# Two-layer step: gated delta and linear attention heads, then state-space heads

A Trainium2 kernel in Tile, and a series of changes to it. Each change is traced through the code, then its result is given.

The kernel takes 512 prompt tokens and 8 single-step samples through two layers: delta-rule and gated-linear-attention heads first, then 16 pairs of state-space heads in four groups. Projections run on the tensor engine as three products of split weights and activations, and the prompt is worked in four chunks of 128 tokens whose states are carried from chunk to chunk. The scalar and vector engines evacuate PSUM and, with the pool engine, apply convolutions, gates, decays and norms, while `nc.sync` DMAs move weights, states and DRAM scratch. Every tile from `sb` or `bank` belongs to a tag with a fixed number of slots (`BUFS`, `PBUFS`); tracked reads and writes order the engines, and a slot passes on once its tile's last access is done. The sample columns 512 to 519 ride along with the prompt and are finished by separate sample code, part of it in `after_gdn` and `after_ssd`.

## The inputs

The reference program's inputs, by name, type and shape:

~~~text
x_prompt: float32 [1, 512, 1024]
x_sample: float32 [8, 1, 1024]
state_gdn_conv: float32 [1, 8, 3, 3072]
state_gdn: float32 [1, 8, 8, 128, 128]
state_gla: float32 [1, 8, 4, 128, 256]
state_ssd_conv: float32 [1, 8, 3, 3072]
state_ssd: float32 [1, 8, 32, 64, 128]
e_pre_g: float32 [1, 1024]
e_post_g: float32 [1, 1024]
e_w_in: float32 [1, 1024, 7200]
e_conv_w: float32 [1, 4, 3072]
e_conv_b: float32 [1, 3072]
gdn_a_log: float32 [1, 8]
gdn_dt_bias: float32 [1, 8]
gdn_norm_g: float32 [1, 128]
gla_w_lr: float32 [1, 16, 512]
gla_b_lr: float32 [1, 512]
gla_norm_g: float32 [1, 256]
e_w_out: float32 [1, 2048, 1024]
o_pre_g: float32 [1, 1024]
o_post_g: float32 [1, 1024]
o_w_in: float32 [1, 1024, 5152]
ssd_conv_w: float32 [1, 4, 3072]
ssd_conv_b: float32 [1, 3072]
ssd_dt_bias: float32 [1, 32]
ssd_a_log: float32 [1, 32]
ssd_d: float32 [1, 32]
ssd_norm_g: float32 [1, 2048]
o_w_out: float32 [1, 2048, 1024]
~~~

## The kernel

This version passes the check below. Parts that the changes do not touch are left out, as marked.

~~~python
from contextlib import ExitStack
import concourse.bass as bass
import concourse.tile as tile
from concourse import mybir
from concourse._compat import with_exitstack
from concourse.masks import make_identity
F32 = mybir.dt.float32
F32R = mybir.dt.float32r
BF16 = mybir.dt.bfloat16
U8 = mybir.dt.uint8
AF = mybir.ActivationFunctionType
ALU = mybir.AluOpType
MULT, ADD, SUB, MIN, MAX, POW = ALU.mult, ALU.add, ALU.subtract, ALU.min, ALU.max, ALU.pow
P = 128
D = 1024
NK = D // P
TP = 512
NS = 8
T = TP + NS
HALF = (slice(0, 256), slice(256, T))
GROUPS = ((0, 1), (2, 3, 4))
C = 128
NC = TP // C
EPS = 1e-6
GH = 8
LH = 4
SH = 32
SG = 4
E_K, E_V, E_GG, E_B, E_A = 1024, 2048, 3072, 4096, 4104
E_LQ, E_LK, E_LV, E_LG, E_LR = 4112, 4624, 5136, 6160, 7184
O_X, O_B, O_C, O_DT = 2048, 4096, 4608, 5120
DKS = float(128 ** -0.5)
POOL_SPLIT = ((0, 8), (5, 8), (3, 8), (0, 8))
NXR = 2
PSET = ()
HEADN = 2
HEADT = ("dec", 2)
BG = 10
WARM = 17
AT = (2, 4, 6, 6, 7)
WEN = "dp"
STAGE = ("st", 4)
FINE = 0
SLOW = (3, 4)
SQD = ((0, 0), (1, 0), (2, 0), (3, 0))
SHARE = ((0, 0),(1,0), (2, 0), (3, 0), (4, 0)), ((0, 0), (2, 0))
LAST = (5, {7: ("dec", 2), 6: ("st",), 5: ("mix",)}), (4, {7: ("dec", 2), 6: ("st",)})
ALIAS = {}
@with_exitstack
def kernel_body(
# ... lines 51 to 77 left out
    ssd_a_log: bass.AP,
    ssd_d: bass.AP,
    ssd_norm_g: bass.AP,
    o_w_out: bass.AP,
# ... lines 82 to 91 left out
    ssd_conv_s: bass.AP,
    ssd_s: bass.AP,
):
    nc = tc.nc
    act, dve, pool, pe = nc.scalar, nc.vector, nc.gpsimd, nc.tensor
    dma = nc.sync.dma_start
    cst = ctx.enter_context(tc.tile_pool(name="cst", bufs=1))
    wrk = ctx.enter_context(tc.tile_pool(name="wrk", bufs=1))
    drm = ctx.enter_context(tc.tile_pool(name="drm", bufs=1, space=bass.MemoryType.DRAM))
    psm = ctx.enter_context(tc.tile_pool(name="psm", bufs=1, space=bass.MemoryType.PSUM))
    BUFS = {
        "raw": 2, "w": 5, "ua": 16, "ub": 16, "kq": 8, "ap": 8, "vg": 8, "f1": 4, "pre": 3, "inv": 4, "ch": 5, "of": 4, "dec": 5, "hp": 1, "tail": 1, "kqg": 2, "sg": 2,
        "st": 2, "sb": 1, "smc": 6, "smp": 4, "sms": 9, "jk": 1, "c5": 4, "c2": 1, "jd": 1, "nss": 1, "nrs": 1, "ors": 3, "smt": 1, "s1": 3, "u1": 2, "s2": 2, "sp": 1, "row": 2,
    }
    PBUFS = {"pj": 2, "po": 2, "pr": 2, "px": 1, "ps": 1}
    uid = [0]
    def sb(shape, dt=F32, tag="f1"):
        uid[0] += 1
        return wrk.tile(shape, dt, name=f"{tag}_{uid[0]}", tag=tag, bufs=BUFS[tag])
    def const(shape, name, dt=F32):
        return cst.tile(shape, dt, name=name)
    def bank(tag):
        uid[0] += 1
        tag = ALIAS.get(tag, tag)
        return psm.tile([P, 512], F32, name=f"{tag}_{uid[0]}", tag=tag, bufs=PBUFS[tag])
    def scratch(shape, name):
        return drm.tile(shape, F32, name=name)
    def c4(ap):
        return ap.rearrange("p (c t) -> p c t", c=NC)
    def bc3(ap, n):
        return ap.unsqueeze(2).to_broadcast([ap.shape[0], ap.shape[1], n])
    def tt(eng, out, a, b, op):
        eng.tensor_tensor(out, a, b, op=op)
    def stt(out, a, s, b, op0, op1):
        dve.scalar_tensor_tensor(out, a, s, b, op0=op0, op1=op1)
    def chunk(c):
        return slice(c * C, (c + 1) * C)
    def chunk_sums(out, src):
        for c in range(NC):
            dve.tensor_tensor_scan(out[:, chunk(c)], ones[0:src.shape[0], :], src[:, chunk(c)], 0.0, op0=MULT, op1=ADD)
    def load_rows(main, extra, tags, between=None):
        rows = []
        for i in range(NC + 1):
            if i == 2 and between:
                between()
            src = main[i * P:(i + 1) * P, :] if i < NC else extra
            rows.append([])
            for q in range(2):
                xt = sb([P, TP], tag=tags[2 * i + q])[0:src.shape[0], :]
                dma(xt, src[:, q * TP:(q + 1) * TP])
                rows[i].append(xt)
        return rows
    def load_w(w, row0, col0):
        raw = sb([P, NK, P], tag="raw")
        dma(raw, w[row0:row0 + D, col0:col0 + P].rearrange("(k p) c -> p k c", p=P))
        return raw
    def xblock(rows, i, k):
        return rows[i][k // 4][:, (k % 4) * P:(k % 4 + 1) * P]
# ... lines 150 to 164 left out
    def early():
        dma(grow, e_pre_g[0].rearrange("(t f) -> t f", f=P))
        first.append(load_w(e_w_in[0], 0, E_K))
# ... lines 168 to 189 left out
    def load_wk(w, ks, col0):
        raw = sb([P, NK, P], tag="raw")
        for h in range(2):
            src = w[ks[4 * h] * P:(ks[4 * h] + 4) * P, col0:col0 + P]
            dma(raw[:, 4 * h:4 * h + 4], src.rearrange("(k p) c -> p k c", p=P))
        return raw
# ... lines 196 to 201 left out
    PJ = ["pj", "pj"]
    def split_w(raw, tag="w", parts=1, fine=None):
        out = []
        for r in range(parts):
# ... lines 206 to 223 left out
    def project_half(wts, rhs, b):
        ps = bank(PJ[npj[0] % len(PJ)])[:, 0:HALF[b].stop - HALF[b].start]
        npj[0] += 1
        for k in range(NK):
            uh, ul = rhs[k]
            wh, wl = wts[k]
            pe.matmul(ps, wh, uh[b], start=(k == 0), stop=False)
            pe.matmul(ps, wh, ul[b], start=False, stop=False)
            i0 = pe.matmul(ps, wl, uh[b], start=False, stop=(k == NK - 1))
        lastmm[:] = [i0.ins]
        return ps
    def project(wts, rhs):
        return [project_half(wts, rhs, b) for b in range(2)]
    def split_tile(tag):
        if tag == "u":
            return sb([P, 256], F32R, tag="ua"), sb([P, T - 256], F32R, tag="ub")
        t = sb([P, T], F32R, tag=tag)
        return t[:, HALF[0]], t[:, HALF[1]]
    def tick():
        for _ in range(BG):
            if bg and next(bg[0], None) is None:
                bg.pop(0)
    def drain():
        while bg:
            if next(bg[0], None) is None:
                bg.pop(0)
    def proj(w, col0, rhs, row0=0):
        tick()
        return project(split_w(load_w(w, row0, col0)), rhs)
    def hsl(ap, b):
        return ap[:, HALF[b]]
    def rsqrt_cols(out, ssum, scale, eps):
        pool.tensor_scalar(out, ssum, scale, eps, op0=MULT, op1=ADD)
        return pool.tensor_tensor(out, out, nhalf[0:out.shape[0], 0:out.shape[1]], op=POW)
    def norm_turn(rows, out, gain, tags, shared=False):
        ss = sb([P, NC + 1, 2], tag="nss")
        rs = sb([P, NC + 1], tag="nrs")
# ... lines 261 to 303 left out
    WE = {"pp": (pool, pool), "dp": (dve, pool), "dd": (dve, dve), "pd": (pool, dve)}[WEN]
# ... lines 305 to 318 left out
    for j, n in ((2, nv), (0, 120), (1, 120)):
        pe.transpose(vps[:, j * P:j * P + n], vrow[j][0:n, :], ident[0:n, 0:n])
    vcol = const([P, nv], "vcol")
    act.activation(vcol, vps[:, 2 * P:2 * P + nv], AF.Copy)
    vhalf = const([P, nv], "vhalf")
    act.activation(vhalf, vps[:, 2 * P:2 * P + nv], AF.Copy, scale=0.5)
    cvw = [const([P, 120], f"cvw{j}") for j in range(2)]
    for j in range(2):
        act.activation(cvw[j], vps[:, j * P:j * P + 120], AF.Copy, scale=0.5)
    start.close()
    def vec(nm, i=0, half=False):
        t = vhalf if half else vcol
        return t[:, voff[nm] + i:voff[nm] + i + 1]
    last1 = const([P, P], "last1")
    pool.memset(last1, 0.0)
    pool.affine_select(last1, last1, pattern=[[0, P]], compare_op=ALU.not_equal, fill=1.0,
                       base=-(P - 1), channel_multiplier=1)
    tri1 = const([P, P], "tri1")
    pool.memset(tri1, 1.0)
    pool.affine_select(tri1, tri1, pattern=[[1, P]], compare_op=ALU.is_ge, fill=0.0,
                       base=0, channel_multiplier=-1)
    tri = tri1.unsqueeze(1).to_broadcast([P, NC, P])
    tri8 = const([P, P], "tri8", U8)
    with tc.issue_after(norms[-1].ins):
        pool.tensor_copy(tri8, tri1)
    gsc = const([P, 4], "gsc")
    pool.memset(gsc, 0.0)
    dma(gsc[32:40, 0:1], gdn_dt_bias.rearrange("o h -> h o"))
    dma(gsc[32:40, 1:2], gdn_a_log.rearrange("o h -> h o"))
    dma(gsc[0:32, 2:3], ssd_dt_bias.rearrange("o h -> h o"))
    dma(gsc[0:32, 3:4], ssd_a_log.rearrange("o h -> h o"))
    dcol = const([P, 16], "dcol")
    for hh in range(2):
        dma(dcol[hh * 64:(hh + 1) * 64, :],
            ssd_d[0].rearrange("(j two) -> two j", two=2)[hh:hh + 1, :].to_broadcast([64, 16]))
    def conv_history(state, cw, name):
        hp = sb([P, 24, NS], tag="hp")
        for g in range(3):
            rows = sb([24, D], tag="st")
            dma(rows, state[0, :, :, g * D:(g + 1) * D].rearrange("b i f -> (b i) f"))
            ps = bank("ps")
            for t in range(8):
                pe.transpose(ps[:, t * 24:(t + 1) * 24], rows[:, t * P:(t + 1) * P], ident[0:24, 0:24])
            pv = ps[:, 0:192].rearrange("p (t b i) -> p t b i", t=8, b=NS)
            dst = hp[:, g * 8:(g + 1) * 8, :]
            tmp = sb([P, 8, NS], tag="sms")
            for i in range(3):
                w = bc3(cw[:, i * 24 + g * 8:i * 24 + (g + 1) * 8], NS)
                if i == 0:
                    tt(dve, dst, pv[:, :, :, 0], w, MULT)
                else:
                    tt(dve, tmp, pv[:, :, :, i], w, MULT)
                    tt(dve, dst, dst, tmp, ADD)
        return hp
    def conv(halves, j, cw, hp, tail, dst):
# ... lines 374 to 376 left out
        for b in range(2) if halves else ():
            act.activation(hsl(xr[:, 3:3 + T], b), halves[b], AF.Copy)
        act.activation(a, xr[:, 3:3 + T], AF.Identity, scale=cw[:, 72 + j:73 + j], bias=cw[:, 96 + j:97 + j])
        pool.tensor_copy(tail[:, :, j], xr[:, TP:TP + 11])
        for i in range(3):
            stt(a[:, 0:TP], xr[:, i:i + TP], cw[:, i * 24 + j:i * 24 + j + 1], a[:, 0:TP], MULT, ADD)
        tt(dve, a[:, TP:T], a[:, TP:T], hp[:, j, :], ADD)
        th = sb([P, T], tag="f1")
        act.activation(th, a, AF.Tanh)
        stt(dst, th, 1.0, a, ADD, MULT)
    def conv_states(tail, hist, out_p, out_s):
        dma(out_s[0, :, 0:2, :], hist[0, :, 1:3, :])
        for c0, n in ((0, 3), (3, 4), (7, 4)):
            ps = bank("ps")
            pe.transpose(ps[0:n * 24, 0:P], tail[:, c0:c0 + n].rearrange("p c t -> p (c t)"), ident)
            rows = sb([n * 24, P], tag="row")
            act.activation(rows, ps[0:n * 24, 0:P], AF.Copy)
            if c0 == 0:
                dma(out_p[0, 0].rearrange("c (t f) -> (c t) f", f=P), rows)
            else:
                for c in range(n):
                    dma(out_s[0, c0 - 3 + c, 2, :].rearrange("(t f) -> t f", f=P), rows[c * 24:(c + 1) * 24, :])
    def gate(halves, g=None):
        g = g or sb([P, T], tag="vg")
        th = sb([P, T], tag="f1")
        for b in range(2) if halves else ():
            act.activation(hsl(g, b), halves[b], AF.Copy)
        act.activation(th, g, AF.Tanh, scale=0.5)
        stt(g, th, 1.0, g, ADD, MULT)
        return g
    def conv_gate(w, cols, rhs, j, cw, hp, tail, dst, last):
        if not last:
            conv(proj(w, cols[0], rhs), j, cw, hp, tail, dst)
            return gate(proj(w, cols[1], rhs))
        tick()
        wts = [split_w(load_w(w, 0, c)) for c in cols]
        into = xrs[xri[0] % NXR][:, 3:3 + T], sb([P, T], tag="vg")
        for b in range(2):
            for i in range(2):
                ph = project_half(wts[i], rhs, b)
                act.activation(hsl(into[i], b), ph, AF.Copy)
        conv(None, j, cw, hp, tail, dst)
        return gate(None, into[1])
    def log_sigmoid(z_, tag):
        e_ = sb([P, T], tag=tag)
        w_ = sb([P, T], tag=tag)
        stt(e_, z_, -1.0, z_, MULT, MIN)
        act.activation(e_, e_, AF.Exp)
        dve.tensor_scalar(w_, e_, 1.0, None, op0=ADD)
        stt(e_, w_, -1.0, e_, ADD, SUB)
        act.activation(w_, w_, AF.Ln)
        tt(pool, w_, w_, e_, SUB)
        stt(z_, z_, 0.0, w_, MIN, SUB)
# ... lines 430 to 530 left out
    def gdn_qk(h):
        kq[h] = sb([P, T], tag="kq"), sb([P, T], tag="kq")
        for m, col in ((0, E_K), (1, 0)):
            conv(proj(e_w_in[0], col + h * P, u0) if h + m else None, (8 if m == 0 else 0) + h, cvw[0], hpe, taile, kq[h][m])
            pool.tensor_copy(skq[:, h, :, m], kq[h][m][:, TP:T])
        gdn_matrices(h)
# ... lines 537 to 592 left out
    def gdn_chain(heads):
        kds, vss, pos, sos, ss = [], [], [], [], [None] * len(heads)
        for h, vT, g in heads:
            ps = bank("pr")
            for c in range(NC):
                pe.transpose(ps[:, chunk(c)], kq[h][0][:, chunk(c)], ident)
            kds.append(sb([P, NC, C], tag="ch"))
            tt(dve, kds[-1], c4(ps), bc3(kdc[:, :, h], C), MULT)
            ps = bank("pr")
            for c in range(NC):
                pe.transpose(ps[:, chunk(c)], vT[:, chunk(c)], ident)
            vss.append(sb([P, NC, C], tag="ch"))
            tt(dve, vss[-1], c4(ps), bc3(sqk[:, :, h], C), MULT)
            pos.append(bank("po"))
            sos.append(sb([P, NC], tag="smc"))
        for c in range(NC):
            cs = chunk(c)
            if c:
                for i, (h, vT, g) in enumerate(heads):
                    pk = bank("pr")
                    pe.matmul(pk[:, 0:C], kq[h][0][:, cs], ss[i], start=True, stop=True)
                    stt(vss[i][:, c, :], pk[:, 0:C], neg[:, c, h:h + 1], vss[i][:, c, :], MULT, ADD)
            us = []
            for i, (h, vT, g) in enumerate(heads):
                pu = bank("pr")
                pe.matmul(pu[:, 0:C], am[h][0][:, c, :], vss[i][:, c, :], start=True, stop=True)
                us.append(sb([P, C], tag="u1"))
                act.activation(us[i], pu[:, 0:C], AF.Copy, scale=ccol[:, c, h:h + 1])
            for i, (h, vT, g) in enumerate(heads):
                pd = bank("pr")
                pe.matmul(pd[:, 0:C], kds[i][:, c, :], us[i], start=True, stop=True)
                sn = sb([P, C], tag="s1")
                if c:
                    stt(sn, ss[i], glast[:, c, h:h + 1], pd[:, 0:C], MULT, ADD)
                    pe.matmul(pos[i][:, cs], kq[h][1][:, cs], ss[i], start=True, stop=False)
                else:
                    dve.tensor_copy(sn, pd[:, 0:C])
                pe.matmul(pos[i][:, cs], am[h][1][:, c, :], us[i], start=(c == 0), stop=True)
                ss[i] = sn
                junk = sb([P, 256], BF16, tag="jk")[:, 0:C]
                act.activation(junk, pos[i][:, cs], AF.Square, accum_out=sos[i][:, c:c + 1])
        for i, (h, vT, g) in enumerate(heads):
            dma(gdn_p[0, 0, h], ss[i])
            r = sb([P, NC], tag="smc")
            stt(r, sos[i], 1.0 / 128.0, oeps[:, :, h], MULT, ADD)
            tt(pool, r, r, nhalf[:, 0:NC], POW)
            on = sb([P, NC, C], tag="ch")
            tt(dve, on, c4(pos[i]), bc3(r, C), MULT)
            pt = bank("pr")
            for c in range(NC):
                pe.transpose(pt[:, chunk(c)], on[:, c, :], ident)
            of = sb([P, T], tag="of")
            stt(of[:, 0:TP], pt, vec("gdng", 0, True), g[:, 0:TP], MULT, MULT)
            if h < 6:
                dma(odr[h], of[:, 0:TP])
            else:
                kept[h] = of
# ... lines 650 to 743 left out
    def gla_head(h, dec):
# ... lines 745 to 747 left out
        for s in range(2):
# ... lines 749 to 754 left out
            for c in range(NC):
                pe.transpose(ps[:, chunk(c)], v_[:, chunk(c)], ident)
            vk = sb([P, NC, C], tag="ch")
            act.activation(vk, c4(ps), AF.Copy)
            vtok.append(vk)
        q_ = sb([P, T], tag="kqg")
        k_ = sb([P, T], tag="kqg")
        hv = proj(e_w_in[0], E_LQ + h * P, u0)
        for b in range(2):
            act.activation(hsl(q_, b), hv[b], AF.Copy, scale=DKS)
        tt(dve, q_, q_, e1, MULT)
        hv = proj(e_w_in[0], E_LK + h * P, u0)
        for b in range(2):
            act.activation(hsl(k_, b), hv[b], AF.Copy)
        tt(dve, k_, k_, e2, MULT)
        pool.tensor_copy(sg[:, 0], q_[:, TP:T])
        pool.tensor_copy(sg[:, 1], k_[:, TP:T])
        ps = bank("pr")
        for c in range(NC):
            pe.transpose(ps[:, chunk(c)], k_[:, chunk(c)], ident)
        kt = sb([P, NC, C], tag="ch")
        act.activation(kt, c4(ps), AF.Copy)
        ps = bank("pr")
        for c in range(NC):
            pe.matmul(ps[:, chunk(c)], k_[:, chunk(c)], q_[:, chunk(c)], start=True, stop=True)
        pm = sb([P, NC, C], tag="ch")
        pool.memset(pm, 0.0)
        dve.copy_predicated(pm, tri8.unsqueeze(1).to_broadcast([P, NC, P]), c4(ps))
        so = sb([P, NC], tag="smc")
        s_ = None
        pos = []
        for c in range(NC):
            cs = chunk(c)
            if c % 2 == 0:
                pos.append(bank("po"))
            po = pos[-1][:, (c % 2) * 256:(c % 2) * 256 + 256]
            if c:
                sp = sb([P, 256], tag="sp")
                pool.tensor_scalar(sp, s_, em[:, c:c + 1], 0.0, op0=MULT, op1=ADD)
            pd = bank("pr")
            for s in range(2):
                es = slice(s * P, (s + 1) * P)
                pe.matmul(pd[:, es], kt[:, c, :], vtok[s][:, c, :], start=True, stop=True)
            sn = sb([P, 256], tag="s2")
            act.activation(sn, pd[:, 0:256], AF.Copy, scale=el[:, c:c + 1])
            if c:
                stt(sn, s_, al[:, c:c + 1], sn, MULT, ADD)
            for s in range(2):
                es = slice(s * P, (s + 1) * P)
                pe.matmul(po[:, es], pm[:, c, :], vtok[s][:, c, :], start=True, stop=(c == 0))
                if c:
                    pe.matmul(po[:, es], q_[:, cs], sp[:, es], start=False, stop=True)
            s_ = sn
            junk = sb([P, 256], BF16, tag="jk")
            act.activation(junk, po, AF.Square, accum_out=so[:, c:c + 1])
        dma(gla_p[0, 0, h], s_)
        r = sb([P, NC], tag="smc")
        rsqrt_cols(r, so, 1.0 / 256.0, EPS)
        on = [sb([P, NC, C], tag="ch") for _ in range(2)]
        for g in range(2):
            for s in range(2):
                tt(dve, on[s][:, 2 * g:2 * g + 2, :], pos[g].rearrange("p (c s e) -> p c s e", c=2, s=2)[:, :, s, :],
                   bc3(r[:, 2 * g:2 * g + 2], C), MULT)
        for s in range(2):
            g = gate(proj(e_w_in[0], E_LG + h * 256 + s * P, u0))
            pool.tensor_copy(sg[:, 4 + s], g[:, TP:T])
            pt = bank("pr")
            for c in range(NC):
                pe.transpose(pt[:, chunk(c)], on[s][:, c, :], ident)
            of = sb([P, T], tag="of")[:, 0:TP]
            stt(of, pt, vec("glag", s, True), g[:, 0:TP], MULT, MULT)
            dma(odr[8 + 2 * h + s], of)
        ps = bank("ps")
        for s in range(2):
            pe.transpose(ps[0:NS, s * P:(s + 1) * P], sg[:, 2 + s], ident)
        vr = sb([NS, 256], tag="row")
        act.activation(vr, ps[0:NS, 0:256], AF.Copy)
        vd = scratch([NS, 256], f"vd{h}")
        dma(vd, vr)
        pq = bank("ps")
        for hb in range(2):
            b0 = hb * 4
            st = sb([P, 4, 256], tag="st")
            dma(st, state_gla[0, b0:b0 + 4, h].rearrange("b d e -> d b e"))
            vb = sb([P, 4, 256], tag="sb")
            dma(vb, vd[b0:b0 + 4].unsqueeze(0).to_broadcast([P, 4, 256]))
            for b in range(4):
                act.activation(st[:, b, :], st[:, b, :], AF.Copy, scale=las[:, b0 + b:b0 + b + 1])
                stt(st[:, b, :], vb[:, b, :], sg[:, 1, b0 + b:b0 + b + 1], st[:, b, :], MULT, ADD)
                pe.matmul(pq[b * 32:b * 32 + 32, hb * 256:hb * 256 + 256],
                          sg[:, 0, b0 + b:b0 + b + 1].to_broadcast([P, 32]), st[:, b, :], start=True, stop=True)
            dma(gla_s[0, b0:b0 + 4, h].rearrange("b d e -> d b e"), st)
        os_ = sb([P, 2, NS], tag="sms")
        rows = sb([P, TP], tag="sb")
        act.activation(rows, pq, AF.Copy)
        pq = bank("ps")
        for r in range(4):
            pe.transpose(pq[:, r * P:(r + 1) * P], rows[:, r * P:(r + 1) * P], ident)
        act.activation(os_.rearrange("p s (r b) -> p r s b", r=2), pq.rearrange("p (r s b x) -> p r s b x", r=2, s=2, x=32)[:, :, :, :, 0], AF.Copy)
        sq = sb([P, 2, NS], tag="sms")
        tt(pool, sq, os_, os_, MULT)
        ps = bank("ps")
        for s in range(2):
            pe.matmul(ps[:, 0:NS], ones, sq[:, s, :], start=(s == 0), stop=(s == 1))
        rr = sb([P, NS], tag="sms")
        dve.tensor_scalar(rr, ps[:, 0:NS], 1.0 / 256.0, EPS, op0=MULT, op1=ADD)
        tt(pool, rr, rr, nhalf[:, 0:NS], POW)
        for s in range(2):
            tt(pool, os_[:, s, :], os_[:, s, :], rr, MULT)
            stt(osm[:, 8 + 2 * h + s], os_[:, s, :], vec("glag", s, True), sg[:, 4 + s], MULT, MULT)
    def gdn_pair(h0):
        heads = []
        for h in (h0, h0 + 1):
            vT = sb([P, T], tag="vg")
            g = conv_gate(e_w_in[0], (E_V + h * P, E_GG + h * P), u0, 16 + h, cvw[0], hpe, taile, vT, h == GH - 1)
            pool.tensor_copy(svg[:, 0, h], vT[:, TP:T])
            pool.tensor_copy(svg[:, 1, h], g[:, TP:T])
            heads.append((h, vT, g))
        gdn_chain(heads)
    def gdn_front(w):
        for h in range(4 * w, 4 * w + 4):
            if h == 4 * w + 2:
                dec = gla_decay(2 * w)
            gdn_qk(h)
        bg.append(gdn_blocks(4 * w))
        gla_head(2 * w, dec)
        drain()
    gdn_front(0)
# ... lines 883 to 896 left out
    lastsp = []
    def load_rhs(dr, smp, ks, tags, stage, m):
        rhs = [(split_tile(tags[j][0]), split_tile(tags[j][1])) for j in range(NK)]
        for b in range(2):
            n = HALF[b].stop - HALF[b].start
            for j in range(0, NK, m):
                k = ks[j]
                if k in kept:
                    for i in range(m) if b else ():
                        pool.tensor_copy(kept[k + i][:, TP:T], smp[:, k + i, :])
                    xs = [hsl(kept[k + i], b) for i in range(m)]
                else:
# ... lines 909 to 920 left out
        return rhs
    def out_project(w, dr, smp, ks, gname, rtags, ptags, mid, add, ltags, share, last, done):
        late, lates = last
        part = []
# ... lines 925 to 938 left out
        def column_sums(ps, at, src, b):
            for c in GROUPS[b]:
                n = P if c < NC else NS
                pe.matmul(ps[0:n, at + c:at + c + 1], src[:, c * P:c * P + n], ones[:, 0:1], start=True, stop=True)
        def parts_of(b):
            return ((P, slice(2 * b, 2 * b + 2)), (NS, slice(NC, NC + 1)))[0:1 + b]
# ... lines 945 to 992 left out
    def next_layer(b, rows, low):
        for c in GROUPS[b]:
            n = P if c < NC else NS
            nrm[c][0] = low[c]
            for q in range(2):
                dma(hdr[c * P:c * P + n, q * TP:(q + 1) * TP], rows[c][q])
        turn(b, rows)
    RT = ["pre"] * 3 + ["inv"] * 4 + ["of"] * 3
    nrm = [[None, None] for c in range(NC + 1)]
    turns = []
    def turn(b, rows):
        if not turns:
            for c in range(NC + 1):
                n = P if c < NC else NS
                nrm[c][1] = sb([P, TP], tag="ap")[0:n, :]
            turns.append(norm_turn(rows, nrm, lambda k: vec("opre", k), ["u"] * (NK - 1) + ["smt"]))
        turns[0][1](b)
    hpo = []
    def after_gdn():
        gdn_samples(4)
        conv_states(taile, state_gdn_conv, gdn_conv_p, gdn_conv_s)
        hpo.append(conv_history(state_ssd_conv, cvw[1], "hpo"))
# ... lines 1015 to 1029 left out
    for b in range(2):
        for i in range(3):
            ph = project_half(wts[i], u1, b)
            if i == 0:
                dve.tensor_scalar(hsl(z2, b), ph, gsc[:, 2:3], -1.0, op0=ADD, op1=MULT)
# ... lines 1035 to 1037 left out
    sd = sb([P, T], tag="ch")
    ea1 = const([P, 1], "ea1")
    with tc.issue_after(i1.ins):
        act.activation(ea1, gsc[:, 3:4], AF.Exp)
    pool.memset(sd, 0.0)
    dve.tensor_scalar(sd[0:32, :], z2[0:32, :], -1.0, None, op0=MULT)
    dve.tensor_scalar(za[0:32, :], z2[0:32, :], ea1[0:32, :], None, op0=MULT)
    chunk_sums(sd[32:64, 0:TP], za[0:32, 0:TP])
    act.activation(sd[32:64, TP:T], za[0:32, TP:T], AF.Exp)
    ldr = scratch([SH, TP], "ldr")
    dma(ldr, sd[32:64, 0:TP])
    s2d = scratch([2, 2, 16, NS], "s2d")
    for m in range(2):
        for hh in range(2):
            dma(s2d[hh, m], sd[m * 32 + hh:m * 32 + 32:2, TP:T])
    lay1 = sb([P, TP], tag="c2")
    sc2 = lay1[:, 256:512].rearrange("p (m j b) -> p m j b", m=2, j=16)
    for hh in range(2):
        dma(sc2[hh * 64:(hh + 1) * 64], s2d[hh].unsqueeze(0).to_broadcast([64, 2, 16, NS]))
    ps = bank("pr")
    for c in range(NC):
        pe.transpose(ps[:, chunk(c)], sd[:, chunk(c)], ident)
    dtl = lay1[:, 0:256].rearrange("p (c h) -> p c h", c=NC)
    act.activation(dtl, c4(ps)[:, :, 0:64], AF.Copy)
    lamc = dtl[:, :, 32:64]
    ps = bank("pr")
    pe.matmul(ps[:, 0:256], last1, dtl.rearrange("p c h -> p (c h)"), start=True, stop=True)
    pv = ps[:, 0:256].rearrange("p (c h) -> p c h", c=NC)[:, :, 32:64]
    slast = sb([P, NC, SH], tag="c5")
    xdc = sb([P, NC, SH], tag="c5")
    act.activation(slast, pv, AF.Exp)
    tt(dve, xdc, pv, lamc, SUB)
    act.activation(xdc, xdc, AF.Exp)
    tailo = sb([P, 11, 24], tag="tail")
    ysm = sb([P, 16, NS], tag="c5")
    zsm = sb([P, 16, NS], tag="c5")
    def sample_norm(g):
        gs = slice(4 * g - 4, 4 * g + 4)
        tt(pool, ysm[:, gs], ysm[:, gs], zsm[:, gs], MULT)
        sq = sb([P, 2, 4, NS], tag="sms")
        yv = ysm[:, gs].rearrange("p (g j) b -> p g j b", g=2)
        tt(pool, sq, yv, yv, MULT)
        sr = sb([P, 2, NS], tag="sms")
        dve.reduce_sum(sr, sq.rearrange("p g j b -> p g b j"), axis=mybir.AxisListType.X)
        ps = bank("ps")
        pe.matmul(ps[:, 0:16], ones, sr.rearrange("p g b -> p (g b)"), start=True, stop=True)
        rr = sb([P, 16], tag="sms")
        dve.tensor_scalar(rr, ps[:, 0:16], 0.25 / 512.0, EPS, op0=MULT, op1=ADD)
        tt(pool, rr, rr, nhalf[:, 0:16], POW)
        for i in range(2):
            for j in range(4):
                pr = 4 * (g - 1 + i) + j
                stt(ysm[:, pr], ysm[:, pr], vec("ssdg", pr, True), rr[:, i * NS:(i + 1) * NS], MULT, MULT)
    left = []
    def ssd_group(g):
        bcm = [sb([P, T], tag="kq") for _ in range(2)]
        for m, col in ((0, O_B), (1, O_C)):
            conv(proj(o_w_in[0], col + g * P, u1) if g else None, 16 + 4 * m + g, cvw[1], hpo, tailo, bcm[m])
        b_, c_ = bcm
        ps = bank("pr")
        for c in range(NC):
            pe.transpose(ps[:, chunk(c)], b_[:, chunk(c)], ident)
        btk = sb([P, NC, C], tag="kqg")
        act.activation(btk, c4(ps), AF.Copy)
        ps = bank("po")
        for c in range(NC):
            pe.matmul(ps[:, chunk(c)], b_[:, chunk(c)], c_[:, chunk(c)], start=True, stop=True)
        cbm = sb([P, NC, C], tag="kqg")
        tt(dve, cbm, c4(ps), tri, MULT)
        ps = bank("ps")
        for m in range(2):
            pe.transpose(ps[0:NS, m * P:(m + 1) * P], bcm[m][:, TP:T], ident)
        br = sb([NS, 256], tag="row")
        act.activation(br, ps[0:NS, 0:256], AF.Copy)
        bd = scratch([2, NS, P], f"bd{g}")
        for m in range(2):
            dma(bd[m], br[:, m * P:(m + 1) * P])
        bcb = [[sb([P, 4, P], tag="inv") for _ in range(2)] for _ in range(2)]
        for m in range(2):
            for q in range(2):
                dma(bcb[m][q], bd[m:m + 1, 4 * q:4 * q + 4].to_broadcast([P, 4, P]))
        def samples(j, x_):
            pr = 4 * g + j
            h0 = 2 * pr
            st = sb([P, NS, P], tag="st")
            dma(st, state_ssd[0, :, h0:h0 + 2].rearrange("b h p n -> (h p) b n"))
            xds = sb([P, NS], tag="sms")
            tt(pool, xds, x_[:, TP:T], sc2[:, 0, pr, :], MULT)
            tmp = sb([P, NS, P], tag="sb")
            for q in range(2):
                tt(pool, tmp[:, 4 * q:4 * q + 4], bcb[0][q], bc3(xds[:, 4 * q:4 * q + 4], P), MULT)
            for b in range(NS):
                act.activation(st[:, b], st[:, b], AF.Copy, scale=sc2[:, 1, pr, b:b + 1])
            tt(dve, st, st, tmp, ADD)
            dma(ssd_s[0, :, h0:h0 + 2].rearrange("b h p n -> (h p) b n"), st)
            ys = sb([P, NS], tag="sms")
            for q in range(2):
                tt(pool, tmp[:, 4 * q:4 * q + 4], bcb[1][q], st[:, 4 * q:4 * q + 4], MULT)
            dve.reduce_sum(ys, tmp, axis=mybir.AxisListType.X)
            stt(ysm[:, pr], x_[:, TP:T], dcol[:, pr:pr + 1], ys, MULT, ADD)
        yt, xd, gts = [], [], []
        for j in range(4):
            pr = 4 * g + j
            h0 = 2 * pr
            x_ = sb([P, T], tag="kq")
            gt = conv_gate(o_w_in[0], (O_X + pr * P, pr * P), u1, pr, cvw[1], hpo, tailo, x_, pr == 15)
            pool.tensor_copy(zsm[:, pr], gt[:, TP:T])
            gts.append(gt)
            ps = bank("pr")
            for c in range(NC):
                pe.transpose(ps[:, chunk(c)], x_[:, chunk(c)], ident)
            sh = [P, NC, 2, 64]
            xdt = sb([P, NC, 2, 64], tag="ch")
            px = ps.rearrange("p (c h e) -> p c h e", c=NC, h=2)
            na = 4 if j == 3 else 0
            for c in range(na):
                for hh in range(2):
                    act.activation(xdt[:, c, hh], px[:, c, hh], AF.Copy, scale=dtl[:, c, h0 + hh:h0 + hh + 1])
            if na < NC:
                tt(dve, xdt[:, na:], px[:, na:], dtl[:, na:, h0:h0 + 2].unsqueeze(3).to_broadcast([P, NC - na, 2, 64]), MULT)
            xd.append(sb([P, NC, P], tag="ap"))
            tt(pool, xd[j].rearrange("p c (h e) -> p c h e", h=2), xdt,
               xdc[:, :, h0:h0 + 2].unsqueeze(3).to_broadcast(sh), MULT)
            po = bank("po")
            for hh in range(2):
                h = h0 + hh
                rb = sb([P, TP], tag="dec")
                dma(rb, ldr[h:h + 1, :].to_broadcast([P, TP]))
                for c in range(NC):
                    act.activation(rb[:, chunk(c)], rb[:, chunk(c)], AF.Relu, scale=-1.0, bias=lamc[:, c, h:h + 1])
                act.activation(rb, rb, AF.Exp, scale=-1.0)
                tt(dve, c4(rb), c4(rb), cbm, MULT)
                for c in range(NC):
                    pe.matmul(po[hh * 64:hh * 64 + 64, chunk(c)], xdt[:, c, hh, :], rb[:, chunk(c)], start=True, stop=True)
            yt.append(sb([P, T], tag="of"))
            y = yt[j][:, 0:TP]
            stt(y, x_[:, 0:TP], dcol[:, pr:pr + 1], po, MULT, ADD)
            if g < SG - 1:
                samples(j, x_)
            else:
                left.append(lambda j=j, x_=x_: samples(j, x_))
        hs = []
        s_ = None
        h0 = 8 * g
        for c in range(NC):
            ps = bank("pr")
# ... lines 1184 to 1186 left out
            if c:
                sh = [P, 8, 64]
                tt(pool, sn.rearrange("p (h e) -> p h e", h=8), s_.rearrange("p (h e) -> p h e", h=8),
                   slast[:, c, h0:h0 + 8].unsqueeze(2).to_broadcast(sh), MULT)
                tt(dve, sn, sn, ps, ADD)
            else:
                act.activation(sn, ps, AF.Copy)
            s_ = sn
            hs.append(sn)
        ps = bank("pr")
        for j in range(4):
            pe.transpose(ps[:, j * P:(j + 1) * P], s_[:, j * P:(j + 1) * P], ident)
        so = sb([P, 4, P], tag="ch")
        act.activation(so, ps.rearrange("p (j n) -> p j n", j=4), AF.Copy)
        dma(ssd_p[0, 0, h0:h0 + 8].rearrange("(j h) p n -> (h p) j n", h=2), so)
        acc = sb([P, TP], tag="ch")
        for j in range(4):
            pr = 4 * g + j
            y = yt[j][:, 0:TP]
            gt = gts[j]
            el = sb([P, TP], tag="pre")
            for hh in range(2):
                dma(el[hh * 64:hh * 64 + 64, :], ldr[2 * pr + hh:2 * pr + hh + 1, :].to_broadcast([64, TP]))
            act.activation(el, el, AF.Exp)
            pi = bank("po")
            for c in range(1, NC):
                pe.matmul(pi[:, chunk(c)], hs[c - 1][:, j * P:(j + 1) * P], c_[:, chunk(c)], start=True, stop=True)
            tt(dve, el[:, C:TP], pi[:, C:TP], el[:, C:TP], MULT)
            tt(dve, y[:, C:TP], y[:, C:TP], el[:, C:TP], ADD)
            tt(pool if j == 3 else dve, y, y, gt[:, 0:TP], MULT)
            if j == 0:
                act.activation(acc, y, AF.Square)
            else:
                sq = sb([P, TP], tag="ch")
                act.activation(sq, y, AF.Square)
                tt(pool, acc, acc, sq, ADD)
        ps = bank("ps")
        for c in range(NC):
            pe.matmul(ps[:, c:c + 1], acc[:, chunk(c)], ones[:, 0:1], start=True, stop=True)
        rc = sb([P, NC], tag="smc")
        dve.tensor_scalar(rc, ps[:, 0:NC], 0.25 / 512.0, EPS, op0=MULT, op1=ADD)
        tt(pool, rc, rc, nhalf[:, 0:NC], POW)
        dg = sb([P, NC, C], tag="dec")
        tt(dve, dg, ident.unsqueeze(1).to_broadcast([P, NC, C]), bc3(rc, C), MULT)
        rs = bank("ps")
        for c in range(NC):
            pe.matmul(rs[:, chunk(c)], ones, dg[:, c, :], start=True, stop=True)
        for j in range(4):
            y = yt[j][:, 0:TP]
            stt(y, y, vec("ssdg", 4 * g + j, True), rs, MULT, MULT)
            if g < SG - 1:
                dma(ydr[4 * g + j], y)
            else:
                kept[4 * g + j] = yt[j]
        if g % 2 == 1:
            if g < SG - 1:
                sample_norm(g)
            else:
                left.append(lambda: sample_norm(g))
    ydr = scratch([16, P, TP], "ydr")
    for g in range(SG):
        ssd_group(g)
    def after_ssd():
        for f in left:
            f()
        conv_states(tailo, state_ssd_conv, ssd_conv_p, ssd_conv_s)
    def finish(b, rows, low):
        for c in GROUPS[b]:
            dst = y_prompt[0, c * P:(c + 1) * P, :] if c < NC else y_sample[:, 0, :]
            for q in range(2):
                dma(dst[:, q * TP:(q + 1) * TP], rows[c][q])
    phase[0] = 1
    out_project(o_w_out[0], ydr, ysm, (range(NK), range(NK, 2 * NK)), "opost",
                ([("u", "u")] * NK, [("kq", "ap")] * NK), ["vg"] * NK,
                after_ssd, lambda: load_rows(hdr[0:TP], hdr[TP:T], RT), ["vg"] * 4 + ["of"], SHARE[1], LAST[1], finish)
_INS = [
    "x_prompt", "x_sample", "state_gdn_conv", "state_gdn", "state_gla", "state_ssd_conv", "state_ssd",
    "e_pre_g", "e_post_g", "e_w_in", "e_conv_w", "e_conv_b", "gdn_a_log", "gdn_dt_bias", "gdn_norm_g",
    "gla_w_lr", "gla_b_lr", "gla_norm_g", "e_w_out", "o_pre_g", "o_post_g", "o_w_in", "ssd_conv_w", "ssd_conv_b",
    "ssd_dt_bias", "ssd_a_log", "ssd_d", "ssd_norm_g", "o_w_out",
]
_OUTS = [
    (1, 512, 1024), (8, 1, 1024),
    (1, 1, 3, 3072), (1, 1, 8, 128, 128), (1, 1, 4, 128, 256), (1, 1, 3, 3072), (1, 1, 32, 64, 128),
    (1, 8, 3, 3072), (1, 8, 8, 128, 128), (1, 8, 4, 128, 256), (1, 8, 3, 3072), (1, 8, 32, 64, 128),
]
def kernel(**inputs):
    import numpy as _np
    import concourse.bacc as _bacc
    import concourse.tile as _tile
    from concourse import mybir as _mybir
    from concourse.bass_utils import run_bass_kernel_spmd as _run
    nc = _bacc.Bacc("TRN2", target_bir_lowering=False, num_devices=1)
    arrays, args = {}, []
    for name in _INS:
        a = _np.ascontiguousarray(inputs[name])
        arrays[f"in_{name}_dram"] = a
        args.append(nc.dram_tensor(f"in_{name}_dram", a.shape, _mybir.dt.from_np(a.dtype), kind="ExternalInput").ap())
    for i, shape in enumerate(_OUTS):
        args.append(nc.dram_tensor(f"out_{i}_dram", shape, F32, kind="ExternalOutput").ap())
    with _tile.TileContext(nc, schedule_with_timeline_sim=True) as tc:
        kernel_body(tc, *args)
    r = _run(nc, [arrays], core_ids=[0])
    return tuple(r.results[0][f"out_{i}_dram"] for i in range(len(_OUTS)))
~~~

## The check

Each version is built for the chip and then run in the instruction-level simulator with its race detector on. The run must end, and the outputs must be finite and agree with the reference within bounds. A version can fail by a data race (a PSUM bank conflict among them), a semaphore race, a deadlock, NaN or inf, wrong values, a read of memory that it has not written, or a refusal by the build. The simulator fills memory that was never written with NaN and refuses most reads of bytes that still belong to an earlier tile. Tile gives a tile its slot at its first write; tiles of one tag take their slots in the order in which the code first writes them, while other ready work may be reordered; a deadlock over slots is found when the kernel is built.

## Change 1, to the kernel above

~~~diff
--- before.py
+++ after.py
@@ -347,10 +347,11 @@
     dma(gsc[32:40, 1:2], gdn_a_log.rearrange("o h -> h o"))
     dma(gsc[0:32, 2:3], ssd_dt_bias.rearrange("o h -> h o"))
     dma(gsc[0:32, 3:4], ssd_a_log.rearrange("o h -> h o"))
+    drow = const([P, SH], "drow")
+    dma(drow, ssd_d.to_broadcast([P, SH]))
     dcol = const([P, 16], "dcol")
     for hh in range(2):
-        dma(dcol[hh * 64:(hh + 1) * 64, :],
-            ssd_d[0].rearrange("(j two) -> two j", two=2)[hh:hh + 1, :].to_broadcast([64, 16]))
+        pool.tensor_copy(dcol[hh * 64:(hh + 1) * 64, :], drow[hh * 64:(hh + 1) * 64, hh:SH:2])
     def conv_history(state, cw, name):
         hp = sb([P, 24, NS], tag="hp")
         for g in range(3):
@@ -831,18 +832,26 @@
         act.activation(vr, ps[0:NS, 0:256], AF.Copy)
         vd = scratch([NS, 256], f"vd{h}")
         dma(vd, vr)
+        qs = sb([P, 2, NS], tag="sms")
+        tt(pool, qs[:, 0], sg[:, 0], las, MULT)
+        tt(pool, qs[:, 1], sg[:, 0], sg[:, 1], MULT)
+        ps = bank("ps")
+        pe.matmul(ps[:, 0:NS], ones, qs[:, 1], start=True, stop=True)
+        qk = sb([P, NS], tag="sms")
+        act.activation(qk, ps[:, 0:NS], AF.Copy)
         pq = bank("ps")
         for hb in range(2):
             b0 = hb * 4
             st = sb([P, 4, 256], tag="st")
             dma(st, state_gla[0, b0:b0 + 4, h].rearrange("b d e -> d b e"))
+            for b in range(4):
+                pe.matmul(pq[b * 32:b * 32 + 32, hb * 256:hb * 256 + 256],
+                          qs[:, 0, b0 + b:b0 + b + 1].to_broadcast([P, 32]), st[:, b, :], start=True, stop=True)
             vb = sb([P, 4, 256], tag="sb")
             dma(vb, vd[b0:b0 + 4].unsqueeze(0).to_broadcast([P, 4, 256]))
             for b in range(4):
                 act.activation(st[:, b, :], st[:, b, :], AF.Copy, scale=las[:, b0 + b:b0 + b + 1])
                 stt(st[:, b, :], vb[:, b, :], sg[:, 1, b0 + b:b0 + b + 1], st[:, b, :], MULT, ADD)
-                pe.matmul(pq[b * 32:b * 32 + 32, hb * 256:hb * 256 + 256],
-                          sg[:, 0, b0 + b:b0 + b + 1].to_broadcast([P, 32]), st[:, b, :], start=True, stop=True)
             dma(gla_s[0, b0:b0 + 4, h].rearrange("b d e -> d b e"), st)
         os_ = sb([P, 2, NS], tag="sms")
         rows = sb([P, TP], tag="sb")
@@ -851,6 +860,9 @@
         for r in range(4):
             pe.transpose(pq[:, r * P:(r + 1) * P], rows[:, r * P:(r + 1) * P], ident)
         act.activation(os_.rearrange("p s (r b) -> p r s b", r=2), pq.rearrange("p (r s b x) -> p r s b x", r=2, s=2, x=32)[:, :, :, :, 0], AF.Copy)
+        qv = sb([P, 2, NS], tag="sms")
+        tt(pool, qv, sg[:, 2:4], qk.unsqueeze(1).to_broadcast([P, 2, NS]), MULT)
+        tt(pool, os_, os_, qv, ADD)
         sq = sb([P, 2, NS], tag="sms")
         tt(pool, sq, os_, os_, MULT)
         ps = bank("ps")
@@ -1164,8 +1176,8 @@
                 rb = sb([P, TP], tag="dec")
                 dma(rb, ldr[h:h + 1, :].to_broadcast([P, TP]))
                 for c in range(NC):
-                    act.activation(rb[:, chunk(c)], rb[:, chunk(c)], AF.Relu, scale=-1.0, bias=lamc[:, c, h:h + 1])
-                act.activation(rb, rb, AF.Exp, scale=-1.0)
+                    dve.tensor_scalar(rb[:, chunk(c)], rb[:, chunk(c)], lamc[:, c, h:h + 1], 0.0, op0=SUB, op1=MIN)
+                act.activation(rb, rb, AF.Exp)
                 tt(dve, c4(rb), c4(rb), cbm, MULT)
                 for c in range(NC):
                     pe.matmul(po[hh * 64:hh * 64 + 64, chunk(c)], xdt[:, c, hh, :], rb[:, chunk(c)], start=True, stop=True)
~~~

The change fills `dcol` by strided copies from a broadcast `drow`, computes the GLA sample output from the incoming `st` plus a `qk`-weighted value term, and moves the `rb` clamp to `dve.tensor_scalar`. Two things are to be checked: whether the early `pq` matmuls plus `qv` equal the readout of the updated state, and whether the subtract, `MIN` and `Exp` give the former decay.

The update leaves `st` as `las * st + k * v`, with `k` in `sg[:, 1]` and `v` in `vb`. Read out with `q` from `sg[:, 0]`, that is the partition sum of `q * las * st`, plus the sum of `q * k` times `v`. `qs[:, 0]` is `q * las`, and the early matmuls read `st` before the in-place `act.activation`, a tracked write-after-read. `ones` against `qs[:, 1]` puts the sum of `q * k` on all 128 partitions; `qk` copies it before `pq` takes the one `ps` bank. `vr` is transposed from `sg[:, 2 + s]`, so `sg[:, 2:4]` is the same `v` in the layout of `os_`, and `qv` is added before `sq`. The `sms` tiles `qs`, `qk`, `os_`, `qv`, `sq`, `rr` are six for nine slots.

The former pair gave `exp(-max(lamc - rb, 0))`. `SUB` then `MIN` with 0.0 gives `min(rb - lamc, 0)`, exactly minus that maximum, so a plain `Exp` returns the same decay, never above 1.

`drow[..., hh:SH:2]` yields 16 entries at `2j + hh`, the entries that `dcol` held.

Verdict: it passes the check.

Result: the version passed the check.

## Change 2, to the kernel above

~~~diff
--- before.py
+++ after.py
@@ -101,7 +101,7 @@
     psm = ctx.enter_context(tc.tile_pool(name="psm", bufs=1, space=bass.MemoryType.PSUM))
     BUFS = {
         "raw": 2, "w": 5, "ua": 16, "ub": 16, "kq": 8, "ap": 8, "vg": 8, "f1": 4, "pre": 3, "inv": 4, "ch": 5, "of": 4, "dec": 5, "hp": 1, "tail": 1, "kqg": 2, "sg": 2,
-        "st": 2, "sb": 1, "smc": 6, "smp": 4, "sms": 9, "jk": 1, "c5": 4, "c2": 1, "jd": 1, "nss": 1, "nrs": 1, "ors": 3, "smt": 1, "s1": 3, "u1": 2, "s2": 2, "sp": 1, "row": 2,
+        "st": 2, "sb": 1, "smc": 6, "smp": 4, "sms": 9, "jk": 1, "c5": 5, "c2": 1, "jd": 1, "nss": 1, "nrs": 1, "ors": 3, "smt": 1, "s1": 3, "u1": 2, "s2": 2, "sp": 1, "row": 2,
     }
     PBUFS = {"pj": 2, "po": 2, "pr": 2, "px": 1, "ps": 1}
     uid = [0]
@@ -1066,7 +1066,9 @@
     slast = sb([P, NC, SH], tag="c5")
     xdc = sb([P, NC, SH], tag="c5")
     act.activation(slast, pv, AF.Exp)
-    tt(dve, xdc, pv, lamc, SUB)
+    nlam = sb([P, NC, SH], tag="c5")
+    dve.tensor_scalar(nlam, lamc, -1.0, None, op0=MULT)
+    tt(dve, xdc, pv, nlam, ADD)
     act.activation(xdc, xdc, AF.Exp)
     tailo = sb([P, 11, 24], tag="tail")
     ysm = sb([P, 16, NS], tag="c5")
@@ -1164,9 +1166,8 @@
                 rb = sb([P, TP], tag="dec")
                 dma(rb, ldr[h:h + 1, :].to_broadcast([P, TP]))
                 for c in range(NC):
-                    act.activation(rb[:, chunk(c)], rb[:, chunk(c)], AF.Relu, scale=-1.0, bias=lamc[:, c, h:h + 1])
-                act.activation(rb, rb, AF.Exp, scale=-1.0)
-                tt(dve, c4(rb), c4(rb), cbm, MULT)
+                    act.activation(rb[:, chunk(c)], rb[:, chunk(c)], AF.Exp, bias=nlam[:, c, h:h + 1])
+                stt(rb, rb, 1.0, cbm.rearrange("p c t -> p (c t)"), MIN, MULT)
                 for c in range(NC):
                     pe.matmul(po[hh * 64:hh * 64 + 64, chunk(c)], xdt[:, c, hh, :], rb[:, chunk(c)], start=True, stop=True)
             yt.append(sb([P, T], tag="of"))
~~~

The change adds a negated copy `nlam` in a `c5` ring grown to five slots, and replaces the `Relu`-then-`Exp` decay with a biased `Exp` clamped by `MIN` inside the product with `cbm`. Two things are to be checked: whether the `c5` ring holds every tile that is live together, and whether `rb` entries with a positive exponent leave the clamp and mask finite and correct.

In the state-space phase the `c5` tiles are `slast`, `xdc`, `nlam`, `ysm` and `zsm`: five tiles of 128 fp32 values, 512 bytes a partition, each. All five are in use across the four groups, and `"c5": 5` gives each its slot. The ring holds.

Along its columns `rb` carries the running sums that `chunk_sums` made, while `lamc` gives the sum at the row's own step s. The old `Relu` of `lamc - rb` had to leave the kept triangle t >= s unchanged, so the sums fall with t. For t < s, `rb - lamc` is therefore positive, a total of up to 127 steps of `-z2 * ea1`. The `Relu` turned those exponents into 0 ahead of `Exp`; the new `AF.Exp, bias=nlam[:, c, h:h + 1]` takes them as they are. Past about 88.7, a mean of 0.70 over 127 steps, fp32 has only inf, and nothing in the printed code keeps the far corner of a chunk below that.

`MIN` with 1.0 and the zero in `cbm` would clear it afterwards, so the product would be unharmed; the check rejects the inf that the activation writes into `rb`.

Verdict: it produces NaN or inf.

Result: the version produced NaN or inf.

~~~text
NonfiniteError: dt.float32@dec_1624_9164_set:[[512, 128], [1, 128]]_acted has 38 nonfinite elements, 0.23193359375%
~~~

## Change 3, to the kernel above

~~~diff
--- before.py
+++ after.py
@@ -1131,9 +1131,9 @@
             tt(dve, st, st, tmp, ADD)
             dma(ssd_s[0, :, h0:h0 + 2].rearrange("b h p n -> (h p) b n"), st)
             ys = sb([P, NS], tag="sms")
-            for q in range(2):
-                tt(pool, tmp[:, 4 * q:4 * q + 4], bcb[1][q], st[:, 4 * q:4 * q + 4], MULT)
-            dve.reduce_sum(ys, tmp, axis=mybir.AxisListType.X)
+            for b in range(NS):
+                junk = sb([P, C], BF16, tag="jd")
+                dve.scalar_tensor_tensor(junk, st[:, b], 1.0, bcb[1][b // 4][:, b % 4], op0=MULT, op1=MULT, accum_out=ys[:, b:b + 1])
             stt(ysm[:, pr], x_[:, TP:T], dcol[:, pr:pr + 1], ys, MULT, ADD)
         yt, xd, gts = [], [], []
         for j in range(4):
~~~

The change replaces the pool products into `tmp` and the `reduce_sum` in `samples` with eight `scalar_tensor_tensor` calls that accumulate into columns of `ys` and discard their products in `junk`. Two things are to be checked: whether each `accum_out` column holds the full sum of `st[:, b]` times its own `bcb[1]` row, and whether the `jd` slot can serve every `junk` tile in turn.

`ys` is an fp32 `[P, NS]` tile with eight columns. Call `b` multiplies the 128 elements of `st[:, b]` by 1.0 and by `bcb[1][b // 4][:, b % 4]`, and `accum_out` puts their sum in `ys[:, b:b + 1]`. `bcb[m][q]` was loaded from `bd[m:m + 1, 4 * q:4 * q + 4]`, so the index names sample `4 * (b // 4) + b % 4`, which is `b`, with `m` = 1 as in the former product. These are the 128 products that `reduce_sum` added along X. The engine computes in fp32; `BF16` is the type of `junk` alone. All eight columns are written before the `stt` into `ysm` reads them, a tracked dependency.

`jd` has one slot. Each `junk`, 256 bytes a partition, is touched by one instruction, the call that writes it, so its slot is free when that call ends. For that slot the next of the eight calls waits on an earlier instruction of its own queue, and the Trainium skill's page "PSUM — Partial Sum Buffer" states that VectorE's queue is strict FIFO. Eight turns pass with no circle.

Verdict: it passes the check.

Result: the version passed the check.

## Change 4, on top of change 1

~~~diff
--- before.py
+++ after.py
@@ -791,7 +791,7 @@
             po = pos[-1][:, (c % 2) * 256:(c % 2) * 256 + 256]
             if c:
                 sp = sb([P, 256], tag="sp")
-                pool.tensor_scalar(sp, s_, em[:, c:c + 1], 0.0, op0=MULT, op1=ADD)
+                act.activation(sp, s_, AF.Copy, scale=em[:, c:c + 1])
             pd = bank("pr")
             for s in range(2):
                 es = slice(s * P, (s + 1) * P)
@@ -871,15 +871,14 @@
         rr = sb([P, NS], tag="sms")
         dve.tensor_scalar(rr, ps[:, 0:NS], 1.0 / 256.0, EPS, op0=MULT, op1=ADD)
         tt(pool, rr, rr, nhalf[:, 0:NS], POW)
-        for s in range(2):
-            tt(pool, os_[:, s, :], os_[:, s, :], rr, MULT)
-            stt(osm[:, 8 + 2 * h + s], os_[:, s, :], vec("glag", s, True), sg[:, 4 + s], MULT, MULT)
+        tt(pool, os_, os_, rr.unsqueeze(1).to_broadcast([P, 2, NS]), MULT)
+        tt(pool, os_, os_, sg[:, 4:6], MULT)
+        tt(pool, osm[:, 8 + 2 * h:10 + 2 * h], os_, bc3(vhalf[:, voff["glag"]:voff["glag"] + 2], NS), MULT)
     def gdn_pair(h0):
         heads = []
         for h in (h0, h0 + 1):
             vT = sb([P, T], tag="vg")
             g = conv_gate(e_w_in[0], (E_V + h * P, E_GG + h * P), u0, 16 + h, cvw[0], hpe, taile, vT, h == GH - 1)
-            pool.tensor_copy(svg[:, 0, h], vT[:, TP:T])
             pool.tensor_copy(svg[:, 1, h], g[:, TP:T])
             heads.append((h, vT, g))
         gdn_chain(heads)
@@ -1171,16 +1170,19 @@
             tt(pool, xd[j].rearrange("p c (h e) -> p c h e", h=2), xdt,
                xdc[:, :, h0:h0 + 2].unsqueeze(3).to_broadcast(sh), MULT)
             po = bank("po")
+            rbs = []
             for hh in range(2):
                 h = h0 + hh
                 rb = sb([P, TP], tag="dec")
+                rbs.append(rb)
                 dma(rb, ldr[h:h + 1, :].to_broadcast([P, TP]))
                 for c in range(NC):
-                    dve.tensor_scalar(rb[:, chunk(c)], rb[:, chunk(c)], lamc[:, c, h:h + 1], 0.0, op0=SUB, op1=MIN)
-                act.activation(rb, rb, AF.Exp)
+                    act.activation(rb[:, chunk(c)], rb[:, chunk(c)], AF.Relu, scale=-1.0, bias=lamc[:, c, h:h + 1])
+                act.activation(rb, rb, AF.Exp, scale=-1.0)
                 tt(dve, c4(rb), c4(rb), cbm, MULT)
-                for c in range(NC):
-                    pe.matmul(po[hh * 64:hh * 64 + 64, chunk(c)], xdt[:, c, hh, :], rb[:, chunk(c)], start=True, stop=True)
+            for c in range(NC):
+                for hh in range(2):
+                    pe.matmul(po[hh * 64:hh * 64 + 64, chunk(c)], xdt[:, c, hh, :], rbs[hh][:, chunk(c)], start=True, stop=True)
             yt.append(sb([P, T], tag="of"))
             y = yt[j][:, 0:TP]
             stt(y, x_[:, 0:TP], dcol[:, pr:pr + 1], po, MULT, ADD)
~~~

The change moves `sp` scaling to the scalar engine, merges the GLA sample gain and gate products, drops a copy into `svg` in `gdn_pair`, and issues the SSD matmuls after both `rb` tiles are built. Two things are to be checked: whether the `dec` ring holds both `rb` tiles until the matmuls read them, and whether everything `gdn_samples` reads from `svg` has been written.

`dec` has five slots. Each `j` writes two `rb` tiles and keeps both in `rbs`, and the eight matmuls that read them need only the `xdt` and `po` of the same `j`. With two tiles per `j`, even two successive `j` fill four slots, and each pair is released by its own matmuls. The matmuls land on partitions 0 to 63 or 64 to 127, each alone with `start=True, stop=True`, so interleaving `hh` changes no sum. This place holds.

In the version it starts from, `gdn_pair` copied two planes per head: `vT[:, TP:T]` to `svg[:, 0, h]` and `g[:, TP:T]` to `svg[:, 1, h]`. `vT` is a local tile that, once `conv_gate` has filled it, is passed on only in `heads`, and `gdn_chain` reads it as `vT[:, chunk(c)]`, columns 0 to 511. The sample values in columns 512 to 519 left the function by the deleted copy.

`gdn_samples(4)` receives one number and no tile, its body is left out here and not touched by the diff, and `svg` is the one place from which it could take these values. The diff gives plane 0 no other write, so the 64 values a partition are read from memory never written. 

Verdict: it reads memory that it has not written, or goes out of bounds.

Result: the version read memory that it had not written, or went out of bounds.

~~~text
RuntimeError: Attempt to read data for sbuf tensor c5_110_578 (id: 116) accessed memory that's uninitialized
~~~

## Change 5, to the kernel above

~~~diff
--- before.py
+++ after.py
@@ -1066,7 +1066,9 @@
     slast = sb([P, NC, SH], tag="c5")
     xdc = sb([P, NC, SH], tag="c5")
     act.activation(slast, pv, AF.Exp)
-    tt(dve, xdc, pv, lamc, SUB)
+    nlam = sb([P, NC, SH], tag="c5")
+    dve.tensor_scalar(nlam, lamc, -1.0, None, op0=MULT)
+    tt(dve, xdc, pv, nlam, ADD)
     act.activation(xdc, xdc, AF.Exp)
     tailo = sb([P, 11, 24], tag="tail")
     ysm = sb([P, 16, NS], tag="c5")
@@ -1164,9 +1166,8 @@
                 rb = sb([P, TP], tag="dec")
                 dma(rb, ldr[h:h + 1, :].to_broadcast([P, TP]))
                 for c in range(NC):
-                    act.activation(rb[:, chunk(c)], rb[:, chunk(c)], AF.Relu, scale=-1.0, bias=lamc[:, c, h:h + 1])
-                act.activation(rb, rb, AF.Exp, scale=-1.0)
-                tt(dve, c4(rb), c4(rb), cbm, MULT)
+                    act.activation(rb[:, chunk(c)], rb[:, chunk(c)], AF.Exp, bias=nlam[:, c, h:h + 1])
+                stt(rb, rb, 1.0, cbm.rearrange("p c t -> p (c t)"), MIN, MULT)
                 for c in range(NC):
                     pe.matmul(po[hh * 64:hh * 64 + 64, chunk(c)], xdt[:, c, hh, :], rb[:, chunk(c)], start=True, stop=True)
             yt.append(sb([P, T], tag="of"))
~~~

The change adds a negated copy `nlam` as a `c5` tile and replaces the `Relu`-then-`Exp` decay with a biased `Exp` clamped by `MIN` inside the product with `cbm`. Two things are to be checked: whether clamping after `Exp` gives the former decay wherever `cbm` is nonzero and finite values elsewhere, and whether the slots of `c5` suffice for all its tiles that are live together.

`MIN` after `Exp` gives `min(exp(x), 1)`, which equals `exp(min(x, 0))` wherever `Exp` is finite. In the kept triangle t >= s the exponent is at most 0, so the decay is the former one. For t < s it is positive and reaches `Exp` unclamped; past about 88.7 fp32 gives inf in `rb`. That fault needs values, and slots are settled earlier, when the kernel is built.

`c5` has four slots. `slast`, `xdc` and `nlam` take three, and `zsm` takes the fourth at `pool.tensor_copy(zsm[:, pr], gt[:, TP:T])` of group 0, ahead of the first `stt(ysm[:, pr], ...)` in `samples`. `ysm` is the fifth tile.

`zsm` is read in `sample_norm` beside `ysm`, so it cannot be released first. `xdc`, `nlam` and `slast` are read up to group 3. Each `x_` is held for the blocked `stt` into `ysm`: groups 0 and 1 leave 4 + 4 = 8 of them, every `kq` slot, even with all their `bcm` tiles gone. Group 2's `bcm` gets no slot, group 3 never comes, no `c5` slot returns, and `ysm` waits for good.

Verdict: it deadlocks.

Result: the version deadlocked.

~~~text
DeadlockException: Deadlock detected!
Tile c5_1561_8779 (needed by I-9021, InstTensorScalarPtr from kernel.py::126) is waiting for a slot of tag 'c5' of pool 'wrk' (bufs=4); all of that tag's slots are held by c5_1557_8771, c5_1558_8772, c5_1559_8774, c5_1562_8780.
Tile pre_1858_10717 (needed by I-10718, InstDMACopy from kernel.py::1210) is waiting for a slot of tag 'pre' of pool 'wrk' (bufs=3); all of that tag's slots are held by pre_1850_10677, pre_1852_10689, pre_1855_10703.
Tile st_1943_11294 (needed by I-11295, InstDMACopy from kernel.py::1125) is waiting for a slot of tag 'st' of pool 'wrk' (bufs=2); all of that tag's slots are held by st_1835_10615, st_1917_11106.
[cut]
~~~
